# Earlier loading of second-phase operand tiles in the down projection, with per-parity load semaphores and a reordered tail of the up projection

A Trainium2 kernel in raw Bass, reviewed for correctness before it was run.

## The reference

~~~python
import math
import jax, jax.numpy as jnp
from jax import lax
import numpy as np
D_MODEL = 1024
BATCH = 1
SEQ = 1024
DEPTH = 2
CHUNK = 64
Q_BLOCK = 128
HEAD_DIM = 64
EPS = 1e-5
NEG = -1e30
A_HEADS = 4
A_V_DIM = 2 * HEAD_DIM
B_HEADS = 4
B_KV_HEADS = 2
B_GROUP = B_HEADS // B_KV_HEADS
B_WINDOW = 128
B_WIN_CHUNKS = B_WINDOW // CHUNK
C_HEADS = 4
N_ALIBI = A_HEADS + B_HEADS
D_MIX = A_HEADS * A_V_DIM + B_HEADS * HEAD_DIM + C_HEADS * HEAD_DIM
D_FF = 4 * D_MODEL
SPLIT_SIZES = (
    A_HEADS * 2 * HEAD_DIM,
    A_HEADS * 2 * HEAD_DIM,
    A_HEADS * A_V_DIM,
    B_HEADS * HEAD_DIM,
    B_KV_HEADS * HEAD_DIM,
    B_KV_HEADS * HEAD_DIM,
    C_HEADS * HEAD_DIM,
    C_HEADS * HEAD_DIM,
    C_HEADS * HEAD_DIM,
    C_HEADS,
)
D_IN = sum(SPLIT_SIZES)
kernel_name = "hybrid_diff_swa_sink_fox_block"
def rmsnorm(x, g):
    xf = x.astype(jnp.float32)
    y = xf * lax.rsqrt(jnp.mean(xf * xf, axis=-1, keepdims=True) + EPS)
    return (y * g.astype(jnp.float32)).astype(x.dtype)
def alibi_slopes():
    s = jnp.asarray([2.0 ** (-8.0 * (i + 1) / N_ALIBI) for i in range(N_ALIBI)], dtype=jnp.float32)
    return s[0::2], s[1::2]
def diff_attention(q, k, v, lam, lam_init, g_sub, slopes):
    B, S, H, _, d = q.shape
    scale = d ** -0.5
    outs = []
    for i in range(S // Q_BLOCK):
        q0 = i * Q_BLOCK
        kend = q0 + Q_BLOCK
        s = jnp.einsum('bqhmd,bkhmd->bhmqk', q[:, q0:kend], k[:, :kend]).astype(jnp.float32) * scale
        pos_q = jnp.arange(q0, kend)
        pos_k = jnp.arange(kend)
        dist = jnp.abs(pos_q[:, None] - pos_k[None, :]).astype(jnp.float32)
        allowed = (pos_k[None, :] // CHUNK) <= (pos_q[:, None] // CHUNK)
        s = jnp.where(allowed, s - slopes[:, None, None, None] * dist, NEG)
        p = jax.nn.softmax(s, axis=-1)
        a = p[:, :, 0] - lam * p[:, :, 1]
        outs.append(jnp.einsum('bhqk,bkhe->bqhe', a.astype(v.dtype), v[:, :kend]))
    o = jnp.concatenate(outs, axis=1)
    o = rmsnorm(o, g_sub) * (1.0 - lam_init)
    return o.reshape(B, S, H * v.shape[-1])
def sliding_window_sink_attention(q, k, v, sinks, slopes):
    B, S, Hkv, G, d = q.shape
    nb = S // Q_BLOCK
    scale = d ** -0.5
    qb = q.reshape(B, nb, Q_BLOCK, Hkv, G, d)
    def windows(t):
        tp = jnp.concatenate([jnp.zeros_like(t[:, :Q_BLOCK]), t], axis=1).reshape(B, nb + 1, Q_BLOCK, Hkv, d)
        return jnp.concatenate([tp[:, :-1], tp[:, 1:]], axis=2)
    kw = windows(k)
    vw = windows(v)
    s = jnp.einsum('bnqhgd,bnjhd->bnhgqj', qb, kw).astype(jnp.float32) * scale
    qi = jnp.arange(Q_BLOCK)
    j = jnp.arange(2 * Q_BLOCK)
    n = jnp.arange(nb)
    dchunk = (qi[:, None] + Q_BLOCK) // CHUNK - j[None, :] // CHUNK
    valid_key = (n[:, None] * Q_BLOCK - Q_BLOCK + j[None, :]) >= 0
    allowed = ((dchunk >= 0) & (dchunk < B_WIN_CHUNKS))[None] & valid_key[:, None, :]
    dist = jnp.abs(qi[:, None] + Q_BLOCK - j[None, :]).astype(jnp.float32)
    s = s - slopes.reshape(Hkv, G)[:, :, None, None] * dist
    s = jnp.where(allowed[:, None, None], s, NEG)
    sink = sinks.reshape(Hkv, G).astype(jnp.float32)[:, :, None, None]
    m = jnp.maximum(s.max(axis=-1, keepdims=True), sink)
    e = jnp.exp(s - m)
    p = e / (e.sum(axis=-1, keepdims=True) + jnp.exp(sink - m))
    o = jnp.einsum('bnhgqj,bnjhd->bnqhgd', p.astype(v.dtype), vw)
    return o.reshape(B, S, Hkv * G * d)
def forgetting_attention(q, k, v, log_f):
    B, S, H, d = q.shape
    scale = d ** -0.5
    cum = jnp.cumsum(log_f, axis=1).transpose(0, 2, 1)
    outs = []
    for i in range(S // Q_BLOCK):
        q0 = i * Q_BLOCK
        kend = q0 + Q_BLOCK
        s = jnp.einsum('bqhd,bkhd->bhqk', q[:, q0:kend], k[:, :kend]).astype(jnp.float32) * scale
        s = s + cum[:, :, q0:kend, None] - cum[:, :, None, :kend]
        pos_q = jnp.arange(q0, kend)
        pos_k = jnp.arange(kend)
        s = jnp.where(pos_k[None, :] <= pos_q[:, None], s, NEG)
        p = jax.nn.softmax(s, axis=-1)
        outs.append(jnp.einsum('bhqk,bkhd->bqhd', p.astype(v.dtype), v[:, :kend]))
    o = jnp.concatenate(outs, axis=1)
    return o.reshape(B, S, H * d)
def setup_inputs(seed: int = 0) -> dict:
    key = jax.random.key(seed)
    ks = jax.random.split(key, 13)
    nrm = jax.random.normal
    f32 = jnp.float32
    x = nrm(ks[0], (BATCH, SEQ, D_MODEL), f32)
    w_in = nrm(ks[1], (DEPTH, D_MODEL, D_IN), f32) * D_MODEL ** -0.5
    a_lambda = 0.1 * nrm(ks[2], (DEPTH, 4, HEAD_DIM), f32)
    a_subln = 1.0 + 0.02 * nrm(ks[3], (DEPTH, A_V_DIM), f32)
    b_sinks = 0.5 * nrm(ks[4], (DEPTH, B_HEADS), f32)
    c_fbias = 3.0 + 0.5 * nrm(ks[5], (DEPTH, C_HEADS), f32)
    w_out = nrm(ks[6], (DEPTH, D_MIX, D_MODEL), f32) * D_MIX ** -0.5
    g_mix = 1.0 + 0.02 * nrm(ks[7], (DEPTH, D_MODEL), f32)
    g_mlp = 1.0 + 0.02 * nrm(ks[8], (DEPTH, D_MODEL), f32)
    w_up = nrm(ks[9], (DEPTH, D_MODEL, D_FF), f32) * D_MODEL ** -0.5
    w_down = nrm(ks[10], (DEPTH, D_FF, D_MODEL), f32) * D_FF ** -0.5
    g_final = 1.0 + 0.02 * nrm(ks[11], (D_MODEL,), f32)
    return {"x": x, "w_in": w_in, "a_lambda": a_lambda, "a_subln": a_subln, "b_sinks": b_sinks,
            "c_fbias": c_fbias, "w_out": w_out, "g_mix": g_mix, "g_mlp": g_mlp,
            "w_up": w_up, "w_down": w_down, "g_final": g_final}
def reference(x, w_in, a_lambda, a_subln, b_sinks, c_fbias, w_out, g_mix, g_mlp, w_up, w_down, g_final):
    B, S, _ = x.shape
    slopes_a, slopes_b = alibi_slopes()
    offsets = np.cumsum(SPLIT_SIZES)[:-1].tolist()
    for l in range(DEPTH):
        h = rmsnorm(x, g_mix[l])
        proj = h @ w_in[l]
        aq, ak, av, bq, bk, bv, cq, ck, cv, cf = jnp.split(proj, offsets, axis=-1)
        lam_init = 0.8 - 0.6 * math.exp(-0.3 * l)
        lv = a_lambda[l].astype(jnp.float32)
        lam = jnp.exp(jnp.sum(lv[0] * lv[1])) - jnp.exp(jnp.sum(lv[2] * lv[3])) + lam_init
        o_a = diff_attention(aq.reshape(B, S, A_HEADS, 2, HEAD_DIM),
                             ak.reshape(B, S, A_HEADS, 2, HEAD_DIM),
                             av.reshape(B, S, A_HEADS, A_V_DIM),
                             lam, lam_init, a_subln[l], slopes_a)
        o_b = sliding_window_sink_attention(bq.reshape(B, S, B_KV_HEADS, B_GROUP, HEAD_DIM),
                                            bk.reshape(B, S, B_KV_HEADS, HEAD_DIM),
                                            bv.reshape(B, S, B_KV_HEADS, HEAD_DIM),
                                            b_sinks[l], slopes_b)
        log_f = jax.nn.log_sigmoid(cf.astype(jnp.float32) + c_fbias[l].astype(jnp.float32))
        o_c = forgetting_attention(cq.reshape(B, S, C_HEADS, HEAD_DIM),
                                   ck.reshape(B, S, C_HEADS, HEAD_DIM),
                                   cv.reshape(B, S, C_HEADS, HEAD_DIM), log_f)
        x = x + jnp.concatenate([o_a, o_b, o_c], axis=-1) @ w_out[l]
        h = rmsnorm(x, g_mlp[l])
        x = x + jnp.square(jax.nn.relu(h @ w_up[l])) @ w_down[l]
    return rmsnorm(x, g_final)
_drawn_inputs = setup_inputs
def setup_inputs(seed=0):
    import zlib
    import numpy as np
    out = dict(_drawn_inputs(seed))
    spreads = {}
    factors = {'a_subln': 4.618, 'b_sinks': 37.517, 'g_final': 23.147, 'c_fbias': 22.976, 'g_mlp': 4.792}
    for name, (base, spread) in spreads.items():
        noise = np.random.default_rng([zlib.crc32(name.encode()), seed]).standard_normal(out[name].shape)
        drawn = base * np.exp(spread * noise) if base else spread * noise
        out[name] = __import__('jax').numpy.asarray(drawn.astype(out[name].dtype))
    for name, factor in factors.items():
        out[name] = (out[name] * factor).astype(out[name].dtype)
    return out
~~~

## The kernel before

This version passed the check below.

Parts that the change does not touch are left out, as marked.

~~~python
import math
from contextlib import ExitStack
import numpy as np
import concourse.bass as bass
from concourse import mybir
F32 = mybir.dt.float32
F32R = mybir.dt.float32r
ALU = mybir.AluOpType
ACT = mybir.ActivationFunctionType
AX = mybir.AxisListType
P = 128
BANK = 512
KB = 1024
class Half:
    def __init__(self, index, step, units, slab=None, side=0):
        self.index, self.step, self.units, self.slab, self.side = index, step, units, slab, side
        self.blocks = sum(n for _, _, n in units)
        self.last = False
        self.used = None
        self.frees = 0
class Slot:
    def __init__(self, step, first, half):
# ... lines 23 to 31 left out
def hybrid_encoder(nc, x, w_in, a_lambda, a_subln, b_sinks, c_fbias, w_out, g_mix, g_mlp,
                   w_up, w_down, g_final, out):
    _, S, D = x.shape
    DEPTH = w_in.shape[0]
    HD = a_lambda.shape[2]
    AH, BH, CH = 4, b_sinks.shape[1], c_fbias.shape[1]
    F = w_up.shape[2]
    CHUNK = 64
    EPS = 1e-5
    NEG = -1e30
    NC = D // P
    NQ = S // P
    assert (S, D, HD, F) == (1024, 1024, 64, 4096) and NC == 8 and NQ == 8 and DEPTH == 2
    OFF_AK = AH * 2 * HD
    OFF_AV = 2 * OFF_AK
    OFF_BQ = OFF_AV + AH * 2 * HD
    OFF_BK = OFF_BQ + BH * HD
    OFF_BV = OFF_BK + BH * HD // 2
    OFF_CQ = OFF_BV + BH * HD // 2
    OFF_CK = OFF_CQ + CH * HD
    OFF_CV = OFF_CK + CH * HD
    OFF_CF = OFF_CV + CH * HD
    D_IN = OFF_CF + CH
    assert D_IN == w_in.shape[2]
    F_ROW = P - CH
    ORDER = [("B", 0), ("B", 1), ("C", 0), ("C", 1), ("A", 0), ("A", 1), ("A", 2), ("A", 3)]
    PAIRS = len(ORDER)
    FIRST_A = 4
    SLOPE_A = [2.0 ** (-8.0 * (2 * h + 1) / (AH + BH)) for h in range(AH)]
    SLOPE_B = [2.0 ** (-8.0 * (2 * h + 2) / (AH + BH)) for h in range(BH)]
    SLOPES = [(SLOPE_B[n], SLOPE_B[2 + n]) if g == "B" else (1.0, 1.0) if g == "C" else (SLOPE_A[n],) * 2
              for g, n in ORDER]
    Q, K, V_ = 0, 1, 2
    SLABS = [None, (0, Q), (0, K), (0, V_), (1, Q), (2, K), (2, Q), (2, V_)]
    for p in range(3, PAIRS):
        SLABS += [(p, Q), (p, K), (p, V_)]
    IN = len(SLABS)
    OUT = IN
    EXTRA = IN + 4
    LATE = 6
    NPARTIAL = 4
    OFIN = [4, 5, 0, 1, 6, 2, 7, 3]
    FINAL_OUT_PS = [0, 1, 3, 0, 1, 3, 0, 1]
    NPLAIN = 2
    NP = (F // P - NPLAIN) // 2
    NFFN = NPLAIN
    LOADS = IN + 9 + NFFN
    DONE = IN + 8 + NFFN
    EVACS = IN + NPARTIAL + 8 + NFFN
    FFN_LOAD, FFN_DONE, FFN_EVAC = IN + 9, IN + 8, IN + NPARTIAL + 8
    NSPLIT = IN - 1
    NTURNS = sum(1 for s in SLABS if s and s[1] == V_)
# ... lines 84 to 91 left out
    NT = PAIRS * NQ
# ... lines 93 to 99 left out
    NPHASE = PHASE0[NT]
    PIECES = {0: [2] * 8, 1: [3, 3, 2, 3, 3, 2, 0, 4], 2: [2, 2, 3, 3, 2, 4, 4, 4], 3: [4, 3, 3, 2, 2, 3, 3, 4],
              4: [4, 3, 3, 2, 3, 3, 2, 4], 5: [4, 3, 3, 2, 3, 3, 2, 4], 6: [4, 3, 3, 2, 3, 3, 2, 3],
              7: [3, 3, 3, 2, 2, 2, 3, 3]}
    MIX_AT = {53: [0, 1], 54: [2, 3], 55: [4, 5], 61: [6]}
    SCALE_AT = {FIRST_A * NQ + 2 * NQ + 3: (0, 2), FIRST_A * NQ + 3 * NQ + 2: (2, 3)}
# ... lines 106 to 133 left out
    MIX_LAST = [add_half(None, [(0, 4 * side, 4)], NC - 1, side) for side in range(2)]
    NHALF = len(halves)
# ... lines 136 to 146 left out
    NUSED = used
# ... lines 148 to 209 left out
    FINAL_PS = (3, 0, 1, 2)
    BY_ACT = (2, 5, 7)
    H = S // 2
    PROD = 7
# ... lines 214 to 217 left out
    KEPT = [P5, P7, P1, P2, P3, P6, P4]
    KORD = [0, 2, 4, 6, 1, 3, 5, 7]
    PHASES = [((P1, 0), (P7, 0)), ((P5, 0), (P6, 0)), ((P3, 0), (P2, 0)),
              ((P1, 1), (P7, 1)), ((P5, 1), (P6, 1)), ((P3, 1), (P2, 1)), ((P4, 0), (P4, 1))]
    NPH = len(PHASES)
    STEPS, UNITS = 4 * NPH, 8 * NPH
    OUTS = 2 * 4 * (NPH - 1) + 4
    FOUR = [[1, 2, 3, 0], [0, 1, 2, 3]]
    def kinds(g):
        return tuple(i for i, _ in PHASES[g // 4])
    LOAD_OF = []
    SUMS_AT = []
# ... lines 230 to 250 left out
    NSUMS, TILE_LOADS = sums, tile_turns
    x_rows = x[0].rearrange("(b p) d -> p b d", p=P)
    out_rows = out[0].rearrange("(b p) d -> p b d", p=P)
    x_saved = nc.dram_tensor("x_saved", (P, NC, S), F32, kind="Internal").ap()
    cum_saved = nc.dram_tensor("cum_saved", (DEPTH, CH * S), F32, kind="Internal").ap()
    plain_saved = nc.dram_tensor("plain_saved", (P, H), F32, kind="Internal").ap()
    b_saved = nc.dram_tensor("b_saved", (PROD, F // P // 4, P, 2, H), F32, kind="Internal").ap()
    s_saved = nc.dram_tensor("s_saved", (DEPTH, 2, 4, P, NC, P), F32, kind="Internal").ap()
    with ExitStack() as ctx:
        def sem(name):
            return ctx.enter_context(nc.semaphore(name))
# ... lines 262 to 264 left out
        W_AT, REGION_AT, PT_AT = 0, (20 * KB, 84 * KB), 148 * KB
        RMS_AT, TMP_AT, GATE_AT, X_AT, T_AT = 156 * KB, 160 * KB, 164 * KB, 168 * KB, 200 * KB
# ... lines 267 to 303 left out
        b_lo = [place(f"b_lo{r}", [P, 16, H], REGION_AT[r] + 32 * KB, F32R) for r in range(2)]
        b_raw = [place(f"b_raw{r}", [P, 16, H], REGION_AT[r] + 32 * KB) for r in range(2)]
        a_hi, a_lo, t_hi, t_lo, t_raw, c_block, c_pair, s_sum, t2_tile = [], [], [], [], [], [], [], [], []
        for l in range(DEPTH):
# ... lines 308 to 339 left out
        NPAR = (2 * DEPTH + 1) * NC
# ... lines 341 to 365 left out
        ps = [ctx.enter_context(nc.psum_tensor(f"ps{i}", [P, 2 * BANK], F32)) for i in range(4)]
# ... lines 367 to 427 left out
        a_loaded = [sem(f"a_loaded{i}") for i in range(2)]
        a_summed = sem("a_summed")
        a_hi_done = sem("a_hi_done")
        a_split = sem("a_split")
        product = sem("product")
        c_copied = sem("c_copied")
        c_read = sem("c_read")
        h_spent = sem("h_spent")
        c_added = sem("c_added")
        u_squared = sem("u_squared")
        ring_stored = [sem(f"ring_stored{i}") for i in range(2)]
        c_stored = {b: sem(f"c_stored{b}") for b in (C11, C22, C21)}
        t13_made = sem("t13_made")
        t2_made = sem("t2_made")
        t4_made = sem("t4_made")
        t13_stored = sem("t13_stored")
        t2_stored = sem("t2_stored")
        t4_stored = sem("t4_stored")
        v_loaded = sem("v_loaded")
        v_made = sem("v_made")
        v_stored = sem("v_stored")
        b_loaded = [sem(f"b_loaded{j}") for j in range(8)]
        b_hi_done = sem("b_hi_done")
        b_split = sem("b_split")
        d_loaded = [sem(f"d_loaded{t}") for t in range(4)]
        d_summed = sem("d_summed")
        d_hi_done = sem("d_hi_done")
        d_split = sem("d_split")
        d_kept = [sem(f"d_kept{m}") for m in range(4)]
        unit_done = sem("unit_done")
        d_added = sem("d_added")
        far_made = sem("far_made")
        block = ctx.enter_context(nc.Block())
        def w_dram(matrix, l):
            return matrix[l].rearrange("(c p) n -> p c n", p=P)
        def w_slot(l, done):
            return (DONE * l + done) % 2
        def bank_of(l, half):
            return (NHALF * l + half.index) % 2
        def pair_bank(n, which):
            if n % 2 == 0:
                return ps[2][:, 0:BANK] if which == "Z" else ps[3][:, 0:BANK] if which == "X" else ps[3][:, BANK:2 * BANK]
            return ps[1][:, 0:BANK] if which == "Z" else ps[0][:, 0:BANK] if which == "X" else ps[0][:, BANK:2 * BANK]
        def products(l, n, i):
            return PROD * (NP * l + n) + i + 1
        def t4_tile(l, n):
            if n == NP - 2:
                return s_sum[l][0][:].rearrange("p c m -> p (c m)")
            return c_block[l][C12 if n == NP - 1 else C21]
        def a_slot(l, n, i):
            return (far_hi, far_lo) if (n, i) == (0, P4) else (a_hi[l][i], a_lo[l][i])
        def free_slot(engine, l, n, i):
            if (n, i) == (0, P4):
                return
            if (n, i) == (1, P4):
                engine.wait_ge(ring_stored[1], 32 * (l + 1))
            elif n:
                engine.wait_ge(product, products(l, n - 1, i))
            elif i == P3:
                engine.wait_ge(ring_stored[0], 32 * (l + 1))
            elif i in (P1, P2):
                engine.wait_ge(slab_done, DONE * l + FFN_DONE + NPLAIN - 1)
            elif i in (P6, P7):
                engine.wait_ge(slab_done, DONE * l + FFN_DONE + NPLAIN)
        def a_source(l, i):
# ... lines 493 to 498 left out
        def loaded_count(l, t, nth):
            return 16 * (TILE_LOADS[t] * l + nth + 1)
        def region_of(l, f):
            return (l + f) % 2
        def out_index(g, side):
# ... lines 504 to 507 left out
        def _(sp):
            sp.dma_start(first_rows[:, :, 0:D // 4], x_rows[:, :, 0:D // 4]).then_inc(x_loaded[0], 16)
            def load(l, n, parts):
                if LOADS * l or not isinstance(n, int) or n:
                    sp.wait_ge(w_split, LOADS * l + n)
                if l and n == 0:
# ... lines 514 to 519 left out
            for l in range(DEPTH):
# ... lines 521 to 581 left out
                def kept(i, n):
                    return b_saved[KEPT.index(i), (n + 1) // 2, :, (n + 1) % 2]
                def store_block(n, b):
                    sp.wait_ge(u_squared, (NPLAIN + 4 * NP) * l + NPLAIN + 4 * n + b + 1)
                    sp.dma_start(kept({C11: P1, C22: P3, C21: P2}[b], n), c_block[l][b]).then_inc(c_stored[b], 16)
                both_t = b_saved[0:2].rearrange("i d p n s -> d n p i s")
                far_t = far[:].rearrange("p (i s) -> p i s", i=2)
                def store_t13(n):
# ... lines 590 to 611 left out
                def load_d(g, name):
                    t, nth, last = LOAD_OF[g][name]
                    f, m = g // 4, g % 4
                    if last is None:
                        if t == 0:
                            sp.wait_ge(product, products(l, NP - 1, P5))
                        elif t < 3:
                            sp.wait_ge(a_split, products(l, NP - 1, P4))
                        else:
# ... lines 621 to 642 left out
                def load_b(f, j):
# ... lines 644 to 647 left out
                    if f == 0:
                        sp.wait_ge(product, products(l, NP - 1, (P5, P6, P7, P4)[j // 2]))
                    elif f == 1:
                        sp.wait_ge(product, products(l, NP - 1, P4))
                        if j == 0:
                            sp.wait_ge(c_stored[C11], 16 * NP * (l + 1))
                            sp.wait_ge(t13_made, NP * (l + 1))
                            sp.wait_ge(t4_stored, 16 * (NP * (l + 1) - 1))
                        elif j == 1:
                            sp.wait_ge(c_stored[C22], 16 * NP * (l + 1))
                            sp.wait_ge(t2_made, NP * (l + 1))
                        elif j == 2:
                            sp.wait_ge(t4_stored, 16 * NP * (l + 1))
                        elif j == 3:
                            sp.wait_ge(t2_stored, 16 * NP * (l + 1))
                            sp.wait_ge(c_stored[C21], 16 * NP * (l + 1))
                    else:
                        sp.wait_ge(unit_done, UNITS * l + 8 * (f - 2) + 6 + side + 1)
                    stored = {P1: c_stored[C11], P3: c_stored[C22], P2: c_stored[C21], P5: t13_stored, P7: t13_stored,
                              P6: t2_stored, P4: t4_stored}[i]
                    sp.wait_ge(stored, 16 * (NP * l + 2 * d + 1))
                    if d == 0:
                        if i in (P1, P2, P3):
                            sp.wait_ge(ring_stored[0 if i == P1 else 1], 32 * (l + 1))
                        else:
                            sp.wait_ge(v_stored, 64 * (l + 1))
                    at = 2 * j
                    sp.dma_start(b_raw[region_of(l, f)][:, at:at + 2], b_saved[KEPT.index(i), d]).then_inc(b_loaded[j], 16)
                for m in range(min(3, NPLAIN)):
                    load(l, FFN_LOAD + m, halves_of(up[m]))
                load_a(0, 0)
                load_a(0, 1)
                store_ring(0)
                load_a(1, 0)
                load_a(1, 1)
                store_ring(1)
                store_block(0, C11)
                store_block(0, C22)
                for n in range(1, NP - 1):
                    if n == 1:
                        store_t13(0)
                        store_block(0, C21)
                        store_t2(0)
                        load_a(2, 0)
                        load_a(2, 1)
                    else:
                        load_a(n + 1, 1)
                        store_t13(n - 1)
                        store_block(n - 1, C21)
                        store_t2(n - 1)
                    if 2 <= n < 6:
# ... lines 699 to 702 left out
                    if 2 <= n < 6:
                        store_plain(n - 2)
                    store_block(n, C11)
                    store_block(n, C22)
                load_d(0, "A21")
                store_t13(NP - 2)
                store_block(NP - 2, C21)
                store_t2(NP - 2)
                store_t4(NP - 2)
                load_b(0, 0)
                load_d(0, "A11")
                load_b(0, 1)
                load_b(0, 2)
                load_b(0, 3)
                load_b(0, 4)
                load_b(0, 5)
                load_d(1, "A11")
                store_block(NP - 1, C11)
                store_block(NP - 1, C22)
                load_b(0, 6)
                load_b(0, 7)
                load_d(1, "A21")
                store_t13(NP - 1)
                store_block(NP - 1, C21)
                store_t2(NP - 1)
                store_t4(NP - 1)
                load_b(1, 0)
                load_b(1, 1)
                for g in range(STEPS):
                    f, m = g // 4, g % 4
                    if f + 1 < NPH and m < 3:
                        load_b(f + 1, 2 * m + 2)
                        load_b(f + 1, 2 * m + 3)
                    if g + 1 < STEPS and kinds(g + 1) == (P5, P6):
                        keep_s2(g + 1)
                    if g + 2 < STEPS:
                        for name in LOAD_OF[g + 2]:
                            load_d(g + 2, name)
                    if f + 2 < NPH and m == 3:
                        load_b(f + 2, 0)
                        load_b(f + 2, 1)
            for i in range(4):
                w = D // 4
                sp.wait_ge(rows_done, sum(1 for c in range(2 * i + 2) if c not in BY_ACT))
                if any(c in BY_ACT for c in range(2 * i + 2)):
                    sp.wait_ge(rows_scaled, sum(1 for c in range(2 * i + 2) if c in BY_ACT))
                sp.dma_start(out_rows[:, :, i * w:(i + 1) * w], rows[:, :, i * w:(i + 1) * w]).then_inc(out_done, 16)
            sp.wait_ge(out_done, 4 * 16)
        @block.gpsimd
        def _(pool):
            pool.memset(par_raw[:], 0.0).then_inc(setup_pool, 1)
            pool.memset(ident_raw[:], 0.0).then_inc(setup_pool, 1)
# ... lines 755 to 818 left out
        def _(act):
            A = nc.scalar
# ... lines 821 to 875 left out
            for l in range(DEPTH):
# ... lines 877 to 930 left out
                def half_high(half):
                    act.wait_ge(turned, NHALF * l + half.index + 1)
                    bank = bank_of(l, half)
                    src = ps[2][:, BANK * bank:BANK * bank + half.blocks * P]
                    if half.slab is not None:
                        c = chunk_of(half.slab)
                        A.activation(wide_hi[here][:, half.slab, at_slab(half)], src, ACT.Copy,
# ... lines 938 to 962 left out
                for s in slots:
                    if s.ended is not None and s.ended < IN:
                        part_high(s.ended)
                    ahead = s.half and s.half.slab is None and s.step % NQ >= 4
                    if ahead:
                        half_high(s.half)
                    for j in s.exps:
                        exponentials(s.step, j)
                    for t in s.stored:
                        finish_o(t)
                    if s.half and not ahead:
                        half_high(s.half)
                    for n in s.split:
                        split_load(l, n)
                    if s.step in SCALE_AT and s.first:
                        rms_of_heads(*SCALE_AT[s.step])
                if slots[-1].summed is not None:
                    finish_o(slots[-1].summed)
                finish_o(NT - 1)
# ... lines 982 to 995 left out
                def t_high(i):
                    act.wait_ge(t_made, 8 * l + 4 + (T1, T3, T2, T4).index(i) + 1)
                    A.activation(t_hi[l][:, i], t_raw[l][:, i], ACT.Copy).then_inc(t_hi_done, 1)
                def square_ring(m):
                    act.wait_ge(evacuated, EVACS * l + FFN_EVAC + m + 1)
                    A.activation(ring[m % 2][:], ring[m % 2][:], ACT.Square).then_inc(u_squared, 1)
                def square_block(n, b):
                    act.wait_ge(c_added, 4 * (NP * l + n) + b + 1)
                    A.activation(c_block[l][b], c_block[l][b], ACT.Square).then_inc(u_squared, 1)
# ... lines 1005 to 1014 left out
                def a_high(n, i):
                    free_slot(act, l, n, i)
                    if i in (P1, P2, P4):
                        act.wait_ge(a_loaded[0 if i == P1 else 1], 16 * (NP * l + n + 1))
                    else:
                        act.wait_ge(a_summed, 4 * (NP * l + n) + (P5, P6, P7, P3).index(i) + 1)
                    A.activation(a_slot(l, n, i)[0][:], a_source(l, i), ACT.Copy).then_inc(a_hi_done, 1)
                def d_high(u):
                    g, side = u // 2, u % 2
                    i = kinds(g)[side]
                    t, nth, _ = raw_of(g, side)
                    if u < 3:
                        act.wait_ge(product, products(l, NP - 1, (P6, P4, P7)[u]))
                    else:
                        act.wait_ge(unit_done, UNITS * l + u - 2)
                    if i in (P5, P6, P7, P3):
                        act.wait_ge(d_summed, NSUMS * l + SUMS_AT[g] + (2 if i == P6 else 1))
                    else:
                        act.wait_ge(d_loaded[t], loaded_count(l, t, nth))
                    A.activation(d_hi[u % 3][:], d_raw[t][:], ACT.Copy).then_inc(d_hi_done, 1)
                def b_high(f, j):
                    r = region_of(l, f)
                    act.wait_ge(b_loaded[j], 16 * (NPH * l + f + 1))
                    A.activation(b_hi[r][:, 2 * j:2 * j + 2], b_raw[r][:, 2 * j:2 * j + 2], ACT.Copy).then_inc(b_hi_done, 1)
                def finish(k):
                    c = KORD[k]
                    act.wait_ge(d_added, OUTS * l + (2 * (STEPS - 8) + 2 * (c // 2) + 2 if k < NC // 2
                                                     else 2 * (STEPS - 4) + c // 2 + 1))
                    if k == 0:
                        act.wait_ge(unit_done, UNITS * l + UNITS - 8)
                        act.wait_ge(d_split, UNITS * l + UNITS - 8)
                    if l + 1 < DEPTH:
                        A.activation(wide_hi[there][:, c], xt[:, c], ACT.Copy,
                                     scale=param[:, 2 * NC * (l + 1) + c:2 * NC * (l + 1) + c + 1]).then_inc(h_hi_done, 1)
                    act.wait_ge(sq_added, NC * (2 * l + 1) + k)
                    A.activation(sq_one[:], xt[:, c], ACT.Square).then_inc(squared, 1)
                    if l + 1 < DEPTH:
                        spill(c)
                        return
                    A.activation(y_rows[c][:], xt[:, c], ACT.Copy,
                                 scale=param[:, 2 * DEPTH * NC + c:2 * DEPTH * NC + c + 1]).then_inc(y_ready, 1)
                for c in range(NC // 2):
                    scale_t(c)
                root_mean_square(2 * l)
# ... lines 1059 to 1076 left out
                a_high(1, P5)
                square_block(0, C11)
                a_high(1, P6)
                square_block(0, C22)
                square_block(0, C12)
                square_block(0, C21)
                copy_out(1, P1)
                for i in (P2, P7, P3, P4):
                    a_high(1, i)
                for n in range(1, NP - 1):
# ... lines 1087 to 1095 left out
                    a_high(n + 1, P6)
                    square_block(n, C11)
                    a_high(n + 1, P2)
                    a_high(n + 1, P7)
                    square_block(n, C22)
                    a_high(n + 1, P3)
                    square_block(n, C12)
                    a_high(n + 1, P4)
                    square_block(n, C21)
                copy_out(NP - 1, P1)
                copy_out(NP - 1, P5)
                copy_out(NP - 1, P6)
                d_high(0)
                b_high(0, 0)
                b_high(0, 1)
                square_block(NP - 1, C11)
                b_high(0, 2)
                b_high(0, 3)
                square_block(NP - 1, C22)
                d_high(1)
                square_block(NP - 1, C12)
                b_high(0, 4)
                b_high(0, 5)
                square_block(NP - 1, C21)
                b_high(0, 6)
                b_high(0, 7)
                for g in range(STEPS):
                    f, m = g // 4, g % 4
                    if g + 1 < STEPS:
                        d_high(2 * g + 2)
                    if f + 1 < NPH:
                        b_high(f + 1, 2 * m)
                    if g + 1 < STEPS:
                        d_high(2 * g + 3)
                    if f + 1 < NPH:
                        b_high(f + 1, 2 * m + 1)
                        continue
                    for k in ((0, 1), (2, 3, 4), (5,), (6,))[m]:
                        finish(k)
                if l + 1 < DEPTH:
                    split_load(l + 1, 0)
                finish(NC - 1)
                if l + 1 < DEPTH:
                    split_load(l + 1, 1)
            root_mean_square(2 * DEPTH - 1)
# ... lines 1141 to 1148 left out
        def _(dve):
            V = nc.vector
# ... lines 1151 to 1208 left out
            for l in range(DEPTH):
# ... lines 1210 to 1224 left out
                def part_low(s):
                    p, kind = SLABS[s]
                    dve.wait_ge(part_hi, NSPLIT * l + s)
                    if kind == V_ and ORDER[p][0] == "C":
                        e = V.tensor_tensor(c_parts[:, kv_slot(p), :, :, 1], ps[1][:].rearrange("p (b m e) -> p b m e", m=2, e=HD),
                                            c_parts[:, kv_slot(p), :, :, 0].bitcast(F32), ALU.subtract)
                    elif kind == V_:
                        e = V.tensor_tensor(v_parts[:, kv_slot(p), :, 1], ps[3 if s == 3 else 1][:].rearrange("p (b d) -> p b d", d=P),
                                            v_parts[:, kv_slot(p), :, 0].bitcast(F32), ALU.subtract)
                    elif kind == Q:
                        e = V.tensor_tensor(q_lo[:, q_slot(p)], part[:], q_hi[:, q_slot(p)].bitcast(F32), ALU.subtract)
                    else:
# ... lines 1237 to 1265 left out
                def biased_max(t, ph):
# ... lines 1267 to 1271 left out
                    dve.wait_ge(scored, NPHASE * l + PHASE0[t] + ph + 1)
                    before = [h.index + 1 for h in halves if h.step is not None and h.step <= t - 2]
                    if before:
                        dve.wait_ge(turned, NHALF * l + before[-1])
# ... lines 1276 to 1324 left out
                def half_low(half):
                    dve.wait_ge(pt_hi_done, NHALF * l + half.index + 1)
                    bank = bank_of(l, half)
                    src = ps[2][:, BANK * bank:BANK * bank + half.blocks * P]
# ... lines 1329 to 1483 left out
                def add_block(n, b):
# ... lines 1485 to 1487 left out
                    V.tensor_tensor(c_block[l][b], c_block[l][b], pair_bank(n, bank), op).then_inc(c_read, 1)
                def rectify(n, b):
                    rms = inv_rms[:, H * (b in (C12, C22)):H * (b in (C12, C22)) + H]
                    src = c_block[l][b]
                    if b == C21:
                        dve.wait_ge(product, products(l, n, P4))
                        if NP * l + n:
                            dve.wait_ge(c_stored[C21], 16 * (NP * l + n))
                            dve.wait_ge(t4_stored, 16 * (NP * l + n) - 16 * (n == NP - 1))
                        src = pair_bank(n, "X")
# ... lines 1498 to 1518 left out
                def make_t4(n):
                    dve.wait_ge(u_squared, squared_blocks(n, C21))
                    if n < NP - 2:
                        dve.wait_ge(c_stored[C21], 16 * (NP * l + n + 1))
                    V.drain()
                    V.tensor_tensor(t4_tile(l, n), c_block[l][C21], t2_tile[l][:], ALU.subtract).then_inc(t4_made, 1)
                def make_plain_t(p):
                    dve.wait_ge(v_loaded, 32 * (4 * l + p + 1))
                    V.tensor_tensor(far_t[:, 0], far_t[:, 0], far_t[:, 1], ALU.add if p == 2 else ALU.subtract).then_inc(v_made, 1)
                def d_sums(g):
# ... lines 1529 to 1532 left out
                    if kinds(g) == (P1, P7):
                        a11, a21 = have("A11"), have("A21")
                        V.tensor_tensor(a21, a11, a21, ALU.subtract).then_inc(d_summed, 1)
                    elif kinds(g) == (P5, P6):
                        a22, a21 = have("A22"), have("A21")
                        V.tensor_tensor(a21, a21, a22, ALU.add).then_inc(d_summed, 1)
                        a11 = have("A11")
                        V.drain()
                        V.tensor_tensor(a11, a21, a11, ALU.subtract).then_inc(d_summed, 1)
                    elif kinds(g) == (P3, P2):
                        s2, a12 = have("S2"), have("A12")
                        V.tensor_tensor(s2, s2, a12, ALU.subtract).then_inc(d_summed, 1)
# ... lines 1545 to 1548 left out
                def b_low(f, j):
                    r, at = region_of(l, f), slice(2 * j, 2 * j + 2)
                    dve.wait_ge(b_hi_done, 8 * NPH * l + 8 * f + j + 1)
                    V.tensor_tensor(b_lo[r][:, at], b_raw[r][:, at], b_hi[r][:, at].bitcast(F32), ALU.subtract).then_inc(b_split, 1)
                def d_add(g, side):
                    i, m = kinds(g)[side], g % 4
# ... lines 1555 to 1563 left out
                    if i == P1:
                        for row in (upper, lower):
                            e = row.rearrange("p (t s) -> p t s", t=2)
                            e = V.tensor_tensor(e, e, two, ALU.add)
                    elif i == P7:
                        e = lower.rearrange("p (t s) -> p t s", t=2)
                        e = V.tensor_tensor(e, e, two, ALU.add)
                    elif i == P5:
                        e = V.tensor_tensor(second, second, two, ALU.subtract)
                    elif i == P6:
                        V.tensor_tensor(lower[:, 0:H], lower[:, 0:H], bank, ALU.add)
                        e = V.tensor_tensor(second, second, two, ALU.add)
                    elif i == P3:
                        e = V.tensor_tensor(upper[:, H:S], upper[:, H:S], bank, ALU.subtract)
                    elif i == P2:
                        e = V.tensor_tensor(upper[:, 0:H], upper[:, 0:H], bank, ALU.add)
                    else:
# ... lines 1581 to 1611 left out
                sum_a(1, 1)
                rectify(0, C11)
                a_low(1, P5)
                rectify(0, C22)
                add_block(0, C12)
                V.drain()
                rectify(0, C12)
                rectify(0, C21)
                make_t13(0)
                a_low(1, P6)
# ... lines 1622 to 1629 left out
                for n in range(1, NP):
                    ahead = n + 1 < NP
                    if n > 1:
                        make_t13(n - 1)
                        make_t2(n - 1)
                    if ahead:
                        a_low(n + 1, P1)
                        if n == 1:
# ... lines 1638 to 1644 left out
                    if n > 1:
                        add_block(n, C11)
                    if ahead:
                        sum_a(n + 1, 2)
                    V.drain()
                    if ahead:
                        sum_a(n + 1, 3)
                    rectify(n, C11)
                    if ahead:
                        a_low(n + 1, P6)
                        a_low(n + 1, P2)
                    if n > 1:
                        add_block(n, C22)
                        V.drain()
                    rectify(n, C22)
                    if 2 <= n < 6:
                        make_plain_t(n - 2)
                    if ahead:
                        a_low(n + 1, P7)
                    else:
                        d_low(0)
                        for j in range(4):
                            b_low(0, j)
                        d_sums(0)
                    add_block(n, C12)
                    V.drain()
                    rectify(n, C12)
                    if ahead:
                        a_low(n + 1, P3)
                    else:
                        d_low(1)
                        b_low(0, 4)
                        b_low(0, 5)
                    rectify(n, C21)
                    if ahead:
                        a_low(n + 1, P4)
                make_t13(NP - 1)
                make_t2(NP - 1)
                make_t4(NP - 1)
                b_low(0, 6)
                b_low(0, 7)
                def next_low(k):
                    if l + 1 < DEPTH:
                        c = KORD[k]
                        h_low(2 * NC * (l + 1) + k + 1, wide_hi[there], wide_lo[there], c, 2 * NC * (l + 1) + c)
                for g in range(STEPS):
                    f, m = g // 4, g % 4
                    if g:
                        d_add(g - 1, 1)
                    if g + 1 < STEPS:
                        d_sums(g + 1)
                        d_low(2 * g + 2)
                    d_add(g, 0)
                    if f + 1 < NPH:
                        b_low(f + 1, 2 * m)
                    if g + 1 < STEPS:
                        d_low(2 * g + 3)
                    if f + 1 < NPH:
                        b_low(f + 1, 2 * m + 1)
                        continue
# ... lines 1705 to 1730 left out
        def _(pe):
            T = nc.tensor
# ... lines 1733 to 1764 left out
            for l in range(DEPTH):
# ... lines 1766 to 1774 left out
                def project(s):
                    pe.wait_ge(w_split, LOADS * l + s + 1)
                    if l and s < 2:
                        pe.wait_ge(d_added, OUTS * l - 2 + 2 * s)
                    elif EVACS * l + s > 1:
                        pe.wait_ge(evacuated, EVACS * l + s - 1)
                    order = KORD if s == 0 and l else range(NC)
# ... lines 1782 to 1810 left out
                def scores(t, ph):
# ... lines 1812 to 1820 left out
                    for n, (q, k) in enumerate(((q_hi, k_hi), (q_hi, k_lo), (q_lo, k_hi))):
                        for j in range(2):
                            half = slice(j * HD, (j + 1) * HD)
                            mm = T.matmul(ps[0][:, BANK * j:BANK * j + key1 - key0], q[half, q_slot(p), i * P:(i + 1) * P],
                                          k[half, kv_slot(p), k0 * P + key0:k0 * P + key1],
                                          start=(n == 0), stop=(n == 2 and not masked))
                    if masked:
                        for j in range(2):
# ... lines 1829 to 1855 left out
                def turn_half(half):
                    if NHALF * l + half.index > 1:
                        pe.wait_ge(pt_split, NHALF * l + half.index - 1)
                    bank = bank_of(l, half)
                    if half.slab is not None:
# ... lines 1861 to 1877 left out
                def values(half):
# ... lines 1879 to 1881 left out
                    k0, blocks = window(t)
                    pe.wait_ge(pt_split, NHALF * l + half.index + 1)
                    if i == 0:
                        pe.wait_ge(split_done, NSPLIT * l + slab_of(p, V_))
# ... lines 1886 to 2031 left out
                def unit(g, side):
# ... lines 2033 to 2042 left out
                    for k in range(4):
                        if m == 0:
                            pe.wait_ge(b_split, 8 * NPH * l + 8 * f + 4 * side + k + 1)
                        for j in range(2):
                            at, c = 8 * side + 2 * k + j, 2 * four[k] + j
# ... lines 2048 to 2064 left out
            for c in range(NC):
                if c == 2:
                    sum_squares(2 * DEPTH - 1)
                if c == 3:
                    pe.wait_ge(rms_done, 2 * DEPTH + 1)
                pe.wait_ge(y_ready, KORD.index(c) + 1)
                pe.wait_ge(d_added, OUTS * DEPTH - 2 if c < 2 else OUTS * DEPTH)
                if c >= 4:
                    before = c - 4
                    if before in BY_ACT:
                        pe.wait_ge(rows_scaled, BY_ACT.index(before) + 1)
                    else:
                        pe.wait_ge(rows_done, sum(1 for o in range(before + 1) if o not in BY_ACT))
                turn(y_rows[c], ps[FINAL_PS[c % 4]], NQ, y_turned)
_INS = ["x", "w_in", "a_lambda", "a_subln", "b_sinks", "c_fbias", "w_out", "g_mix", "g_mlp", "w_up", "w_down", "g_final"]
def kernel(**inputs):
# ... lines 2081 to 2084 left out
    for name in _INS:
        a = np.ascontiguousarray(inputs[name])
        arrays[f"in_{name}_dram"] = a
        args.append(nc.dram_tensor(f"in_{name}_dram", a.shape, mybir.dt.from_np(a.dtype), kind="ExternalInput").ap())
    shape = inputs["x"].shape
    args.append(nc.dram_tensor("out_0_dram", shape, F32, kind="ExternalOutput").ap())
# ... lines 2091 to 2094 left out
~~~

## The change

The change shortens the hand-over from the up projection to the Strassen-style down projection. Two operand tiles of phase 1 are fetched as soon as the up products are finished, and the loads of tiles 6 and 7 move forward into the freed place. Loads of consecutive phases can now overlap, so each tile index gets one load semaphore per phase parity. On ScalarE and VectorE, the last C21 block is rectified and squared before the phase-0 work on tiles 4 and 5, so that its stores can start sooner.

~~~diff
--- before.py
+++ after.py
@@ -445,9 +445,9 @@
         t4_stored = sem("t4_stored")
         v_loaded = sem("v_loaded")
         v_made = sem("v_made")
         v_stored = sem("v_stored")
-        b_loaded = [sem(f"b_loaded{j}") for j in range(8)]
+        b_loaded = [[sem(f"b_loaded{f}_{j}") for j in range(8)] for f in range(2)]
         b_hi_done = sem("b_hi_done")
         b_split = sem("b_split")
         d_loaded = [sem(f"d_loaded{t}") for t in range(4)]
         d_summed = sem("d_summed")
@@ -671,9 +671,9 @@
                             sp.wait_ge(ring_stored[0 if i == P1 else 1], 32 * (l + 1))
                         else:
                             sp.wait_ge(v_stored, 64 * (l + 1))
                     at = 2 * j
-                    sp.dma_start(b_raw[region_of(l, f)][:, at:at + 2], b_saved[KEPT.index(i), d]).then_inc(b_loaded[j], 16)
+                    sp.dma_start(b_raw[region_of(l, f)][:, at:at + 2], b_saved[KEPT.index(i), d]).then_inc(b_loaded[f % 2][j], 16)
                 for m in range(min(3, NPLAIN)):
                     load(l, FFN_LOAD + m, halves_of(up[m]))
                 load_a(0, 0)
                 load_a(0, 1)
@@ -720,8 +720,10 @@
                 store_block(NP - 1, C11)
                 store_block(NP - 1, C22)
                 load_b(0, 6)
                 load_b(0, 7)
+                load_b(1, 4)
+                load_b(1, 5)
                 load_d(1, "A21")
                 store_t13(NP - 1)
                 store_block(NP - 1, C21)
                 store_t2(NP - 1)
@@ -729,9 +731,12 @@
                 load_b(1, 0)
                 load_b(1, 1)
                 for g in range(STEPS):
                     f, m = g // 4, g % 4
-                    if f + 1 < NPH and m < 3:
+                    if f == 0 and m < 2:
+                        load_b(1, 4 * m + 2)
+                        load_b(1, 4 * m + 3)
+                    elif 0 < f < NPH - 1 and m < 3:
                         load_b(f + 1, 2 * m + 2)
                         load_b(f + 1, 2 * m + 3)
                     if g + 1 < STEPS and kinds(g + 1) == (P5, P6):
                         keep_s2(g + 1)
@@ -1033,9 +1038,9 @@
                         act.wait_ge(d_loaded[t], loaded_count(l, t, nth))
                     A.activation(d_hi[u % 3][:], d_raw[t][:], ACT.Copy).then_inc(d_hi_done, 1)
                 def b_high(f, j):
                     r = region_of(l, f)
-                    act.wait_ge(b_loaded[j], 16 * (NPH * l + f + 1))
+                    act.wait_ge(b_loaded[f % 2][j], 16 * ((NPH + 1 - f % 2) // 2 * l + f // 2 + 1))
                     A.activation(b_hi[r][:, 2 * j:2 * j + 2], b_raw[r][:, 2 * j:2 * j + 2], ACT.Copy).then_inc(b_hi_done, 1)
                 def finish(k):
                     c = KORD[k]
                     act.wait_ge(d_added, OUTS * l + (2 * (STEPS - 8) + 2 * (c // 2) + 2 if k < NC // 2
@@ -1113,11 +1118,11 @@
                 b_high(0, 3)
                 square_block(NP - 1, C22)
                 d_high(1)
                 square_block(NP - 1, C12)
+                square_block(NP - 1, C21)
                 b_high(0, 4)
                 b_high(0, 5)
-                square_block(NP - 1, C21)
                 b_high(0, 6)
                 b_high(0, 7)
                 for g in range(STEPS):
                     f, m = g // 4, g % 4
@@ -1670,13 +1675,13 @@
                     V.drain()
                     rectify(n, C12)
                     if ahead:
                         a_low(n + 1, P3)
-                    else:
+                    rectify(n, C21)
+                    if not ahead:
                         d_low(1)
                         b_low(0, 4)
                         b_low(0, 5)
-                    rectify(n, C21)
                     if ahead:
                         a_low(n + 1, P4)
                 make_t13(NP - 1)
                 make_t2(NP - 1)
~~~

## The check

The check is the build for the chip, then a run in the instruction-level simulator with its race detector on. The run must end, and the outputs must be finite and agree with the reference within bounds. The ways it can end:

A. it passes
B. a data race: two accesses to the same memory (SBUF, PSUM or DRAM) that nothing orders, a PSUM bank conflict among them
C. a semaphore race: a wait that different increments can meet, or an increment or clear that is not ordered with a wait and can change what the wait sees
D. deadlock or hang: instructions wait on each other for ever, whether the build finds the cycle, the simulator stops, or the run times out
E. NaN or inf turns up in an output or on the way
F. wrong values: finite, but they differ from the reference by more than the check allows
G. a read of memory that was never written or still holds another tile's data, or an access out of bounds
H. the build refuses the kernel: no space, an operand or instruction that the hardware rules do not allow, or a check of the builder such as low-precision accumulation
I. the chip stops the program with an error

## The review, before the run

**Load coverage.** For `f=1`, tiles 4 and 5 load before the step loop, then 0 and 1. Tiles 2 and 3 follow at `m=0`, and 6 and 7 at `m=1` through `4 * m + 2`. Each tile loads once. For `0 < f < NPH - 1` the old pattern remains, and `m == 3` still supplies tiles 0 and 1 of phase `f + 2`. Step `g=2` loads no phase-1 tile, and none is missing.

**Semaphore counts.** `NPH` is 7. Even phases 0, 2, 4, 6 give four increments of 16 per layer, and `(7+1)//2 = 4`. Odd phases 1, 3, 5 give three, and `(7+1-1)//2 = 3`.
- Layer 1, `f=6` waits for 16·8, the eighth even load.
- Layer 1, `f=5` waits for 16·6, the sixth odd load.

Loads `f` and `f+2` share a semaphore, but the later one waits on `unit_done`, which follows the earlier `b_high`. The split is needed, because `load_b(0,4)` and `load_b(1,4)` can now both be in flight. The Trainium skill's page "DMA: Bandwidth & Descriptors" asks for one semaphore per in-flight slot. The change adds eight semaphores.

**Destination of the early loads (least trusted place).** These loads used to follow the waits of `load_b(1,0)` to `load_b(1,3)` in SP order. Now only `products(l, NP - 1, P4)` protects bytes 16–24 KB of `b_raw[(l+1)%2]`.
- Each `j` covers 2·512·4 = 4 KB, which is one chunk of the low half of the FFN activations. Tiles 4 and 5 are therefore chunks 4 and 5.
- `OFIN = [4, 5, 0, 1, 6, 2, 7, 3]` finishes pairs (c, c+4), so the contraction appears to split into chunks 0–3 and 4–7.
- The one quadrant that the seven products do not need is then in chunks 0–3. The explicit waits for C11, C22, t2, t4 and C21 sit on `j` 0–3, which fits that placement.
- Chunks 4 and 5 hold product operands, read only by TensorE. P4 is the last product, so its count covers those reads.

The placement lines are not shown, so some risk remains.

**Source of the early loads.** Side 1 of phase 1 is P6 with `FOUR[0] = [1,2,3,0]`, so tiles 4 and 5 read `d` = 1 and 2. They wait for 3 and 5 completed `t2_stored` increments per layer, and 14 stores precede them in SP order. The store of `NP - 1` goes to `d=7`, at other bytes. Tile 7 (`d=0`) needs `v_stored`, which `load_b(0,7)` has already awaited.

**Deadlock.** `rectify(14, C21)` needs product P4, the C21 store of tile 13 and the t4 store of tile 12. SP issues both stores before it reaches the phase-0 `load_b` loads.
- VectorE first needs `d_high(0)` and `b_high(0,0..3)`. ScalarE runs those before its C21 square.
- `d_high(1)` needs `d_sums(0)`, which VectorE runs before `add_block(14, C12)`.
- `b_low(0,4..5)` wait for ScalarE work that comes after the C21 square, and `rectify` has already released that square.

No cycle appears. The early SP loads wait for nothing later than P4, which `load_b(0,6)` already awaits.

**Counter order.** `c_added` and `u_squared` still advance C11, C22, C12, C21. `b_hi_done` and `b_split` still advance 0 to 7, and `d_hi_done` and `d_split` keep their order.

**VectorE hazards.** `rectify(C12)` followed directly by `rectify(C21)` already occurs for tile 0. `d_low(1)` still follows a drain after `d_sums(0)`. For `n < 14` the emitted order is unchanged.

**PSUM.** The read of `pair_bank(n, "X")` now precedes `d_low(1)`, so `unit(0,1)` is released later relative to it than before. Bank ordering can only become stricter.

**Numerics and initialisation.** Formulas, accumulation order and shapes are unchanged. Each tile has its own load wait before `b_high`.

Chances: A 88%, B 5%, C 2%, D 2%, E 0.5%, F 1%, G 0.5%, H 0.7%, I 0.3%.

Forecast: A

## The result

The version passed the check. It also gave the right result on a Trainium2 chip.

## An earlier try

An earlier version of this change failed with a semaphore race:

~~~text
SemaphoreRace: Activation (I-3856) waits for semaphore $200 b_loaded4 >= 16, which can be met by SP (I-605) (incremented it to 16) and also by SP (I-624) (incremented it to 32): on hardware the wait may pass after either.
~~~

From that version to this one:

~~~diff
--- before.py
+++ after.py
@@ -440,19 +440,19 @@
         t13_made = sem("t13_made")
         t2_made = sem("t2_made")
         t4_made = sem("t4_made")
         t13_stored = sem("t13_stored")
         t2_stored = sem("t2_stored")
         t4_stored = sem("t4_stored")
         v_loaded = sem("v_loaded")
         v_made = sem("v_made")
         v_stored = sem("v_stored")
-        b_loaded = [sem(f"b_loaded{j}") for j in range(8)]
+        b_loaded = [[sem(f"b_loaded{f}_{j}") for j in range(8)] for f in range(2)]
         b_hi_done = sem("b_hi_done")
         b_split = sem("b_split")
         d_loaded = [sem(f"d_loaded{t}") for t in range(4)]
         d_summed = sem("d_summed")
         d_hi_done = sem("d_hi_done")
         d_split = sem("d_split")
         d_kept = [sem(f"d_kept{m}") for m in range(4)]
         unit_done = sem("unit_done")
         d_added = sem("d_added")
@@ -666,19 +666,19 @@
                     stored = {P1: c_stored[C11], P3: c_stored[C22], P2: c_stored[C21], P5: t13_stored, P7: t13_stored,
                               P6: t2_stored, P4: t4_stored}[i]
                     sp.wait_ge(stored, 16 * (NP * l + 2 * d + 1))
                     if d == 0:
                         if i in (P1, P2, P3):
                             sp.wait_ge(ring_stored[0 if i == P1 else 1], 32 * (l + 1))
                         else:
                             sp.wait_ge(v_stored, 64 * (l + 1))
                     at = 2 * j
-                    sp.dma_start(b_raw[region_of(l, f)][:, at:at + 2], b_saved[KEPT.index(i), d]).then_inc(b_loaded[j], 16)
+                    sp.dma_start(b_raw[region_of(l, f)][:, at:at + 2], b_saved[KEPT.index(i), d]).then_inc(b_loaded[f % 2][j], 16)
                 for m in range(min(3, NPLAIN)):
                     load(l, FFN_LOAD + m, halves_of(up[m]))
                 load_a(0, 0)
                 load_a(0, 1)
                 store_ring(0)
                 load_a(1, 0)
                 load_a(1, 1)
                 store_ring(1)
                 store_block(0, C11)
@@ -1033,19 +1033,19 @@
                     else:
                         act.wait_ge(unit_done, UNITS * l + u - 2)
                     if i in (P5, P6, P7, P3):
                         act.wait_ge(d_summed, NSUMS * l + SUMS_AT[g] + (2 if i == P6 else 1))
                     else:
                         act.wait_ge(d_loaded[t], loaded_count(l, t, nth))
                     A.activation(d_hi[u % 3][:], d_raw[t][:], ACT.Copy).then_inc(d_hi_done, 1)
                 def b_high(f, j):
                     r = region_of(l, f)
-                    act.wait_ge(b_loaded[j], 16 * (NPH * l + f + 1))
+                    act.wait_ge(b_loaded[f % 2][j], 16 * ((NPH + 1 - f % 2) // 2 * l + f // 2 + 1))
                     A.activation(b_hi[r][:, 2 * j:2 * j + 2], b_raw[r][:, 2 * j:2 * j + 2], ACT.Copy).then_inc(b_hi_done, 1)
                 def finish(k):
                     c = KORD[k]
                     act.wait_ge(d_added, OUTS * l + (2 * (STEPS - 8) + 2 * (c // 2) + 2 if k < NC // 2
                                                      else 2 * (STEPS - 4) + c // 2 + 1))
                     if k == 0:
                         act.wait_ge(unit_done, UNITS * l + UNITS - 8)
                         act.wait_ge(d_split, UNITS * l + UNITS - 8)
                     if l + 1 < DEPTH:
~~~

## Why

**The shared load semaphore is the place the runs decide.** The earlier try had the same moves and the same reordering. By the diff it differs from this version only in `b_loaded`, and it stopped with a semaphore race on `b_loaded4 >= 16`.

With the old formula `16 * (NPH * l + f + 1)`, the value 16 belongs to `l = 0`, `f = 0`, so the waiter is `b_high(0, 4)`. The first two SP increments of that semaphore are `load_b(0, 4)` and the moved `load_b(1, 4)`. Nothing made the second wait for ScalarE to consume the first.

The Trainium skill's page "DMA: Bandwidth & Descriptors" says why this matters. A DMA's 16 arrives in pieces from separate engines, so two transfers in flight can together fill a count before the first has landed.

In the version before, `load_b(1, 4)` came after `load_b(1, 0)` in SP order, and `load_b(1, 0)` waits for `t13_made` at `NP * (l + 1)`. VectorE ran `make_t13(NP - 1)` only after `b_low(0, 4)`, which waits for `b_high(0, 4)`. The early load stepped around that chain.

**Two parities are enough.** Phases `f` and `f + 2` share a semaphore. For `f >= 2` the load waits `unit_done, UNITS * l + 8 * (f - 2) + 6 + side + 1`. That unit belongs to the last step of phase `f - 2`; the `m == 0` unit of the same phase and side, earlier in the count, waits on `b_split`, which follows the earlier `b_high`. Across the layer turn, phase 6 meets phase 0 and phase 5 meets phase 1. Those loads wait on `product` counts of layer 1, which come after layer 0's down projection.

**The counts match.** Even phases add four increments of 16 per layer and odd phases three.
- Layer 1, `f = 0` waits for 80, and `f = 6` waits for 128.
- Layer 1, `f = 1` waits for 64, and `f = 5` waits for 96.

Writing `NPH // 2` for both parities would give layer 1, `f = 0` a wait of 64. Layer 0's four even loads already reach that value, so ScalarE could read a tile too soon (not run).

**The reordering on ScalarE needs the one on VectorE.** ScalarE now runs `square_block(NP - 1, C21)` before `b_high(0, 4)`. VectorE now runs `rectify(n, C21)` before `b_low(0, 4)`.

Suppose only ScalarE had been changed. ScalarE would stand at the C21 square, with `b_high(0, 4)` after it. VectorE would stand at `b_low(0, 4)`, with `rectify(n, C21)` after it. The square waits for `c_added`, and `b_low` waits for `b_hi_done`, so each would wait for what lies behind the other: a deadlock (not run). The increment of `c_added` is in lines left out; its place in `rectify` is read from the order of calls.

**The sources of the early tiles are stored in time.** Tiles 4 and 5 are P6 tiles for `d` = 1 and 2, if the left-out lines of `load_b` use the `FOUR[0]` order that `unit` uses. They need three and five `t2_stored` completions in the layer. SP has issued 14 such stores by then, those of `n` = 0 to 13. The store still to come, `n = 14`, goes to `d = 7`, which is other memory.

**The SP order adds no later wait.** `load_b(1, 4)` waits for `products(l, NP - 1, P4)`, which `load_b(0, 6)` and `load_b(0, 7)` have already awaited.

**The destination of the early tiles.** Beyond that product, the `f == 1` branch has extra waits only for `j` 0 to 3. What else lived in the bytes of tiles 4 and 5 is not visible. The passing run with the race detector on is the evidence that the product count covers it.

**What is not settled.** The failing report names tile 4 only. Whether other tiles would also have raced on shared semaphores is not run. No run shows whether the change saves time.

## On a chip

The version also gave the right result on a Trainium2 chip, but one right run does not show that every completion order is safe. By the skill's DMA page, increments from separate DMA engines land independently, so the ordering rests on the code's waits, which the race detector checked; no chip run of the earlier try is shown.

## The review in hindsight

The forecast was right. The step that decided it was "The split is needed, because `load_b(0,4)` and `load_b(1,4)` can now both be in flight." The earlier try failed on exactly that pair, and the review also checked the split counts with numbers for both parities.

One gap is real. "Loads `f` and `f+2` share a semaphore, but the later one waits on `unit_done`" covers only pairs within a layer. Phase 6 followed by phase 0 of the next layer, and phase 5 followed by phase 1, also share a semaphore. They are ordered by the `product` waits in the `f == 0` and `f == 1` branches, which the review did not name here.

The deadlock part found no cycle in the new order, which was right. It did not say that the ScalarE reordering depends on the VectorE one, although moving the square on ScalarE alone would have closed a cycle. The destination of the early tiles was inferred from `OFIN` and marked as doubtful, which was fair.

## What to carry to other kernels

When a DMA load is moved earlier, check whether the previous load on the same semaphore has been consumed before the new one is issued. The waits ahead of its old place in the issue order may have been the only thing ordering them. If two can be in flight while a wait asks for only one of them, give each its own semaphore, then recount every wait value over all phases and layers, including the turn from one layer to the next, since the parities may not have equal counts.
